# A change to a kernel

A Trainium2 kernel in Tile. Each change is traced through the code before it is run; then its result is given, and at the end why.

## The inputs

From the reference program:

~~~python
D_MODEL = 1024
BATCH = 1
SEQ = 256
DEPTH = 1
HEAD_DIM = 64
NSA_KV_GROUPS = 2
NSA_HEADS = (D_MODEL // 2) // HEAD_DIM
NSA_HPG = NSA_HEADS // NSA_KV_GROUPS
NSA_WIDTH = NSA_HEADS * HEAD_DIM
NSA_BRANCHES = 3
CMP_BLOCK = 32
CMP_STRIDE = 16
CMP_HIDDEN = 256
SEL_BLOCK = 64
SEL_TOPN = 16
WINDOW = 512
DIFF_QK_DIM = 64
DIFF_V_DIM = 2 * DIFF_QK_DIM
DIFF_HEADS = (D_MODEL - NSA_WIDTH) // DIFF_V_DIM
DIFF_WIDTH = DIFF_HEADS * DIFF_V_DIM
MIX_WIDTH = NSA_WIDTH + DIFF_WIDTH
N_ATTN_HEADS = NSA_HEADS + DIFF_HEADS
OFF_NSA_KV = NSA_WIDTH
OFF_NSA_GATE = OFF_NSA_KV + NSA_BRANCHES * 2 * NSA_KV_GROUPS * HEAD_DIM
OFF_DIFF_Q = OFF_NSA_GATE + NSA_HEADS * NSA_BRANCHES
OFF_DIFF_K = OFF_DIFF_Q + DIFF_HEADS * 2 * DIFF_QK_DIM
OFF_DIFF_V = OFF_DIFF_K + DIFF_HEADS * 2 * DIFF_QK_DIM
IN_COLS = OFF_DIFF_V + DIFF_WIDTH
REL_BUCKETS = 32
REL_MAX_DIST = 128
PEER_HEADS = 8
PEER_NKEYS = 128
PEER_EXPERTS = PEER_NKEYS ** 2
PEER_TOPK = 16
PEER_QDIM = 256
QBLOCK = 128
def setup_inputs(seed: int = 0) -> dict:
    key = jax.random.key(seed)
    ks = jax.random.split(key, 22)
    f32 = jnp.float32
    L, D = DEPTH, D_MODEL
    def nrm(k, shape, sd):
        return sd * jax.random.normal(k, shape, f32)
    return {
        'x': nrm(ks[0], (BATCH, SEQ, D), 1.0),
        'c': nrm(ks[1], (BATCH, D), 1.0),
        'rel_bias': nrm(ks[2], (REL_BUCKETS, N_ATTN_HEADS), 0.5),
        'ada_w': nrm(ks[3], (L, D, 6 * D), 0.5 * D ** -0.5),
        'ada_b': nrm(ks[4], (L, 6 * D), 0.02),
        'norm1_g': 1.0 + nrm(ks[5], (L, D), 0.02),
        'norm2_g': 1.0 + nrm(ks[6], (L, D), 0.02),
        'w_in': nrm(ks[7], (L, D, IN_COLS), D ** -0.5),
        'w_out': nrm(ks[8], (L, MIX_WIDTH, D), MIX_WIDTH ** -0.5),
        'cmp_pos': nrm(ks[9], (L, 2, CMP_BLOCK, HEAD_DIM), 0.02),
        'cmp_w1': nrm(ks[10], (L, 2, CMP_BLOCK * HEAD_DIM, CMP_HIDDEN), (CMP_BLOCK * HEAD_DIM) ** -0.5),
        'cmp_w2': nrm(ks[11], (L, 2, CMP_HIDDEN, HEAD_DIM), CMP_HIDDEN ** -0.5),
        'lam_q1': nrm(ks[12], (L, DIFF_QK_DIM), 0.1),
        'lam_k1': nrm(ks[13], (L, DIFF_QK_DIM), 0.1),
        'lam_q2': nrm(ks[14], (L, DIFF_QK_DIM), 0.1),
        'lam_k2': nrm(ks[15], (L, DIFF_QK_DIM), 0.1),
        'diff_subln_g': 1.0 + nrm(ks[16], (L, DIFF_V_DIM), 0.02),
        'peer_wq': nrm(ks[17], (L, D, PEER_HEADS * PEER_QDIM), D ** -0.5),
        'peer_sub_keys': nrm(ks[18], (L, 2, PEER_NKEYS, PEER_QDIM // 2), (PEER_QDIM // 2) ** -0.5),
        'peer_u': nrm(ks[19], (L, PEER_EXPERTS, D), D ** -0.5),
        'peer_v': nrm(ks[20], (L, PEER_EXPERTS, D), 1.0),
        'final_g': 1.0 + nrm(ks[21], (D,), 0.02),
    }
def setup_inputs(seed=0):
    import zlib
    import numpy as np
    out = dict(_drawn_inputs(seed))
    spreads = {}
    factors = {'norm1_g': 4.566,
     'cmp_pos': 22.009,
     'lam_q1': 2.972,
     'lam_q2': 21.916,
     'diff_subln_g': 19.554,
     'final_g': 7.544,
     'norm2_g': 3.745}
    for name, (base, spread) in spreads.items():
        noise = np.random.default_rng([zlib.crc32(name.encode()), seed]).standard_normal(out[name].shape)
        drawn = base * np.exp(spread * noise) if base else spread * noise
        out[name] = __import__('jax').numpy.asarray(drawn.astype(out[name].dtype))
    for name, factor in factors.items():
        out[name] = (out[name] * factor).astype(out[name].dtype)
    return out
~~~

## The kernel

This version passes the check below. Parts that the changes do not touch are left out, as marked.

~~~python
import math
from contextlib import ExitStack
import numpy as np
import concourse.bacc as bacc
import concourse.bass as bass
import concourse.tile as tile
from concourse import mybir
from concourse._compat import with_exitstack
from concourse.bass_utils import run_bass_kernel_spmd
from concourse.masks import make_identity
F32 = mybir.dt.float32
F32R = mybir.dt.float32r
BF16 = mybir.dt.bfloat16
F16 = mybir.dt.float16
U32 = mybir.dt.uint32
I32 = mybir.dt.int32
AF = mybir.ActivationFunctionType
ALU = mybir.AluOpType
AX = mybir.AxisListType
PSUM = bass.MemoryType.PSUM
P = 128
D = 1024
CHUNKS = "dq3 q0 ck dq0 dk0 q2 dk1 cv k0 dk2 dq2 q3 k1 dk3 dq1 q1".split()
ORDER = """
# ... lines 25 to 32 left out
KD = 8
T = 256
EPS = 1e-6
NEG = -1e30
LAM_INIT = 0.8 - 0.6 * math.exp(0.0)
NCMP = 15
PH = 8
TK = 16
NT = 8
LAST = 3
@with_exitstack
def block_kernel(ctx: ExitStack, tc: tile.TileContext, I, out):
    nc = tc.nc
    V, S, G, PE = nc.vector, nc.scalar, nc.gpsimd, nc.tensor
    keep = ctx.enter_context(tc.tile_pool(name="keep", bufs=1))
    raw_pool = ctx.enter_context(tc.tile_pool(name="raw", bufs=5))
    hl_pool = ctx.enter_context(tc.tile_pool(name="hl", bufs=3))
    dram = ctx.enter_context(tc.tile_pool(name="dram", bufs=1, space=bass.MemoryType.DRAM))
    def load(src, n=D, pool=None, name="raw", **kw):
        t = (pool or raw_pool).tile([P, D], F32, name=name, **kw)
        nc.sync.dma_start(t[:, :n], src)
        return t
    def split(src, hi, lo, eng=None):
        S.copy(hi, src)
        return (eng or V).tensor_sub(lo, src, hi.bitcast(F32))
    def split_tile(t, n=D, eng=None):
        hi = hl_pool.tile([P, D], F32R, name="w_hi")
        lo = hl_pool.tile([P, D], F32R, name="w_lo")
        split(t[:, :n], hi[:, :n], lo[:, :n], eng)
        return hi, lo
    def load_split(src, n=D, eng=None, first=False):
        if first:
            with tc.high_priority(offset=None if first is True else first):
                return split_tile(load(src, n), n, eng)
        return split_tile(load(src, n), n, eng)
    def mm3(ps, w, m, start, stop):
        PE.matmul(ps, w[0], m[0], start=start, stop=False)
        PE.matmul(ps, w[0], m[1], start=False, stop=False)
        PE.matmul(ps, w[1], m[0], start=False, stop=stop)
    h2_stack = ExitStack()
    h2_pool = h2_stack.enter_context(tc.tile_pool(name="h2p", bufs=1, side="right"))
    h2all = h2_pool.tile([P, 2, KD, T], F32R, name="h2")
    h2 = (h2all[:, 0], h2all[:, 1])
    h2d = dram.tile([P, 2, KD, T], F32, name="h2d")
    ident = keep.tile([P, P], F32, name="ident")
    make_identity(nc, ident)
    mod = keep.tile([P, 48], F32, name="mod")
    x2d = dram.tile([2, P, D], F32, name="x2d")
    ph1 = ExitStack()
    one = ph1.enter_context(tc.tile_pool(name="one", bufs=1))
    sm = ph1.enter_context(tc.tile_pool(name="sm", bufs=4))
    pst = ph1.enter_context(tc.tile_pool(name="pst", bufs=2, space=PSUM))
    psp = ph1.enter_context(tc.tile_pool(name="psp", bufs=2, space=PSUM))
    early_stack = ExitStack()
    early = early_stack.enter_context(tc.tile_pool(name="early", bufs=1))
    def bank(tag):
        return (pst if tag == "tr" else psp).tile([P, 512], F32, name=tag)
    rms_ones = one.tile([P, P], F32, name="rms_ones")
    V.memset(rms_ones, 1.0 / D)
    eps_t = one.tile([P, 1], F32, name="eps_t")
# ... lines 93 to 95 left out
    c_row = early.tile([1, D], F32, name="c_row")
    nc.sync.dma_start(c_row, I["c"][None, :])
    cond = one.tile([P, D], F32, name="cond")
    xT = one.tile([P, KD, T], F32, name="xT")
    rows = one.tile([P, 65], F32, name="rows")
    nc.scalar.dma_start(rows, I["rows"])
    n1, n2, ada_b, subg = rows[:, 0:8], rows[:, 8:16], rows[:, 16:64], rows[:, 64:65]
    cmpc = one.tile([P, 544], F32, name="cmpc")
    pos = cmpc[:, 0:32].rearrange("p (a b) -> p a b", a=2)
    w2 = cmpc[:, 32:544].rearrange("p (a b c) -> p a b c", a=2, b=2)
    th = early.tile([P, D], F32, name="th")
    def ada_load(ct):
        w = early.tile([P, D], F32, name="adaw", bufs=4)
        nc.sync.dma_start(w, I["ada_w"][ct])
        return w
    def ada_sum(ct, w):
        return V.tensor_tensor_reduce(out=w, in0=w, in1=cond, scale=D / 2, scalar=0.0,
                               op0=ALU.mult, op1=ALU.add, accum_out=mod[:, ct:ct + 1])
    def ada_bias(lo, hi):
        V.tensor_add(mod[:, lo:hi], mod[:, lo:hi], ada_b[:, lo:hi])
    ss = bank("tr")
    sq1 = early.tile([P, KD, T], F32, name="sq1")
    rstd1 = early.tile([P, T], F32, name="rstd1")
    bias = one.tile([P, 12, T], F32, name="bias")
    rowmask = one.tile([P, 1], F32, name="rowmask")
    V.memset(rowmask, 1.0)
    V.memset(rowmask[0:31], 0.0)
    nlam = one.tile([P, 1], F32, name="nlam")
    subs = one.tile([P, 1], F32, name="subs")
    hflat = early.tile([P, 1348], F32, name="small")
# ... lines 126 to 130 left out
    R = 32
    fdr = dram.tile([12, R, 384], F32, name="fdr")
    def late_loads():
        nc.sync.dma_start(cmpc, I["cmp_small"])
        nc.sync.dma_start(hflat[:, 1024:1280], I["lam"].partition_broadcast(P))
        nc.gpsimd.dma_start(fdr, fsb[:, None, :].to_broadcast([12, R, 384]))
    def bias_sum():
        fps = bank("tr")
        PE.matmul(fps[:12, :384], buckets[:, 384:396], buckets[:, 0:384], start=True, stop=True)
        S.copy(fsb, fps[:12, :384])
    def bias_load():
        for a in range(P // R):
            nc.gpsimd.dma_start(bias[a * R:(a + 1) * R],
                                bass.AP(tensor=fdr.tensor, offset=fdr.offset + 127 - a * R,
                                        ap=[[383, R], [384 * R, 12], [1, T]]))
    def lambdas():
        for i in range(2):
            V.tensor_tensor_reduce(out=lj, in0=lam[:, 2 * i], in1=lam[:, 2 * i + 1], scale=1.0, scalar=0.0,
                                   op0=ALU.mult, op1=ALU.add, accum_out=ls[:, i:i + 1])
        S.activation(ls[:, 0:2], ls[:, 0:2], AF.Exp)
        V.tensor_sub(nlam, ls[:, 1:2], ls[:, 0:1])
        V.tensor_scalar_add(nlam, nlam, -LAM_INIT)
        V.tensor_scalar_mul(subs, subg, 1.0 - LAM_INIT)
    def norm_split(x, scale, rstd, shift, hi, lo, pool):
        t = pool.tile([P, T], F32, name="nrm", bufs=2)
        V.scalar_tensor_tensor(t, x, scale, rstd, ALU.mult, ALU.mult)
        S.activation(hi, t, AF.Identity, bias=shift)
        V.scalar_tensor_tensor(lo, t, shift, hi.bitcast(F32), ALU.add, ALU.subtract)
    pend_ada = iter(range(16, 40))
    mark = []
    def more_ada(fence=False):
        ct = next(pend_ada, None)
        if ct is None:
            return
        w = wk.tile([P, D], F32, name="adal", bufs=3)
        nc.sync.dma_start(w, I["ada_w"][ct])
        if fence and mark:
            with tc.issue_after(mark[-1].ins):
                ada_sum(ct, w)
        else:
            ada_sum(ct, w)
    gs = one.tile([P, KD], F32, name="gs")
    h1 = (one.tile([P, KD, T], F32R, name="h1_hi"), one.tile([P, KD, T], F32R, name="h1_lo"))
    pre = []
    wts = {}
    def k_load(k):
        wts[k] = [load(I["w_inK"][k]), load(I["w_inK2"][k])]
        wts[k, "ada"] = [ada_load(k), ada_load(8 + k)]
    def k_prep(k):
# ... lines 180 to 183 left out
        hl = [early.tile([P, D], F32R, name=f"wb{l}", bufs=2) for l in range(2)]
# ... lines 185 to 188 left out
        t = early.tile([P, T], F32, name="nrm", bufs=2)
# ... lines 190 to 193 left out
    def k_mm(k):
        if not pre:
            pre.extend(bank(t) for t in ("mm", "mm", "tr", "tr", "lg", "lg", "o", "o"))
        for i in range(16):
            w, c = (wts[k][0], i * P) if i < 8 else (wts[k][1], (i - 8) * P)
            c = slice(c, c + P)
            mm3(pre[i // 2][:, (i % 2) * T:(i % 2 + 1) * T], (w[0][:, c], w[1][:, c]), (h1[0][:, k], h1[1][:, k]),
                k == 0 and i % 2 == 0, k == KD - 1 and i % 2 == 1)
# ... lines 202 to 233 left out
    wk = ph1.enter_context(tc.tile_pool(name="wk", bufs=2))
    done = set()
    def need(*fs):
        for f in fs:
            if f not in done:
                raise RuntimeError(f"order: {f}")
# ... lines 240 to 257 left out
    ctok = [[wk.tile([P, 512], F32R, name=n, bufs=b).rearrange("p (o b) -> p o b", o=16)
             for n, b in (("e_sb", 8), ("cd", 2))] for kv in range(2)]
    def evac_ctok(kv):
        def f(ps):
            full = wk.tile([P, 512], F32, name="lg_sb", bufs=3).rearrange("p (o b) -> p o b", o=16)
            for g in range(2):
                src = ps[g * 64:(g + 1) * 64].rearrange("p (b o) -> p o b", o=16)
                for half in range(2):
                    pr = slice(64 * half, 64 * half + 64)
                    V.tensor_add(full[pr, :, g * 15:(g + 1) * 15], src[:, :, half:half + 15],
                                 pos[pr, kv, :, None].to_broadcast([64, 16, 15]))
            hi, lo = [x[:, :, 0:30] for x in ctok[kv]]
            return split(full[:, :, 0:30], hi, lo)
        return f
    KH = one.tile([P, 512], F32R, name="KH")
    KL = one.tile([P, 512], F32R, name="KL")
    KC = [one.tile([P, 2, 16], F32R, name=f"KC{l}") for l in range(2)]
    def evac_key(i):
        def f(ps):
            sl = slice(256 * i, 256 * i + 256)
            return split(ps, KH[:, sl], KL[:, sl])
        return f
    def put_query(ps, q):
        S.activation(q[0], ps, AF.Copy, scale=-0.125)
        return V.scalar_tensor_tensor(q[1], ps, -0.125, q[0].bitcast(F32), ALU.mult, ALU.subtract)
    Q = [None] * 4
    def evac_query(i):
        def f(ps):
            Q[i] = [wk.tile([P, T], F32R, name=f"q{i}{l}", bufs=1) for l in range(2)]
            return put_query(ps, Q[i])
        return f
    def qk(q, k, pr, ts, outs):
        for i, (x, y) in enumerate(((0, 0), (0, 1), (1, 0))):
            for out, rhs in zip(outs, k[y]):
                PE.matmul(out, q[x][pr, ts], rhs, start=i == 0, stop=i == 2)
    vst = [one.tile([P, 2, 2, 64], F32, name=f"vst{t}") for t in range(2)]
    gate = [one.tile([P, 24], F32, name=f"gate{t}") for t in range(2)]
    dvt = [None, None]
    def evacA(t, ps):
        pv = ps[:, 0:256].rearrange("p (b g d) -> p b g d", b=2, g=2)
        S.copy(vst[t], pv)
        S.activation(gate[t], ps[:, 256:280], AF.Exp, scale=-1.0)
        V.tensor_scalar_add(gate[t], gate[t], 1.0)
        V.reciprocal(gate[t], gate[t])
        if t == 1:
            done.add("nA")
    def evacB(t, ps):
        dvt[t] = wk.tile([P, 512], F32, name="cd")
        S.copy(dvt[t], ps)
        if t == 1:
            done.add("nB")
    vbd = [one.tile([P, 256], F32, name=f"vbd{g}") for g in range(2)]
    pcz = [one.tile([P, 8, 32], F32, name=f"pcz{t}") for t in range(2)]
    for z in vbd + pcz:
        G.memset(z, 0.0)
    hidT = [one.tile([P, 2, 32], F32, name=f"hidT{kv}") for kv in range(2)]
    def cmp_gen():
        for kv in range(2):
# ... lines 316 to 323 left out
            hd = wk.tile([32, 256], F32, name="hd", bufs=1)
# ... lines 325 to 353 left out
    def logits_softmin(ps, b, lg, e, mcol, scol):
        mark.append(V.tensor_tensor_reduce(out=lg, in0=ps, in1=b, scale=1.0, scalar=3.0e38,
                                           op0=ALU.add, op1=ALU.min, accum_out=mcol))
        S.activation(e, lg, AF.Exp, bias=mcol, scale=-1.0, accum_out=scol)
    def nsa_c(t):
# ... lines 359 to 366 left out
        cl = sm.tile([P, 8, 16], F32, name="cl")[:, :, 0:ncm]
        mc = sm.tile([P, 8], F32, name="mc")
        sc = sm.tile([P, 8], F32, name="sc")
# ... lines 370 to 386 left out
    def nsa_p(g, t):
# ... lines 388 to 392 left out
        mcol = sm.tile([P, 4, 2], F32, name="mcol")
        scol = sm.tile([P, 4, 2], F32, name="scol")
# ... lines 395 to 397 left out
        for h in range(4):
# ... lines 399 to 402 left out
            lg = wk.tile([P, 512], F32, name="lg_sb", bufs=3)
            e = wk.tile([P, 512], F32, name="e_sb", bufs=8)
# ... lines 405 to 411 left out
        rc = sm.tile([P, 4, 2], F32, name="rc")
# ... lines 413 to 428 left out
    def nsa_o(g, t):
# ... lines 430 to 436 left out
        ptc = wk.tile([P, P], F32, name="ptc", bufs=1)
        S.copy(ptc, tp[:, 0:P])
        blocks = [(b, sb) for b in range(2) for sb in range(t + 1)]
        for bi, (b, sb) in enumerate(blocks):
# ... lines 441 to 444 left out
            pt = wk.tile([P, 512], F32, name="pt", bufs=3)
# ... lines 446 to 452 left out
        on = wk.tile([P, T], F32, name="on", bufs=1)
        S.copy(on, o)
        yield
        tp = bank("tr")
        for i in range(2):
            PE.transpose(tp[:, i * P:(i + 1) * P], on[:, i * P:(i + 1) * P], ident)
        split(tp[:, 0:T].rearrange("p (k t) -> p k t", k=2), mixed[0][:, 2 * g:2 * g + 2, ts],
              mixed[1][:, 2 * g:2 * g + 2, ts])
        done.add(("o", g, t))
        yield
    DQ = [None] * 4
    DK = [None] * 4
    p01 = [None] * 4
    def evac_dq(h):
        def f(ps):
            DQ[h] = [wk.tile([P, T], F32R, name=f"dq{l}", bufs=4) for l in range(2)]
            return put_query(ps, DQ[h])
        return f
    def evac_dk(h):
        def f(ps):
            DK[h] = [wk.tile([P, T], F32R, name=f"dk{l}", bufs=4) for l in range(2)]
            return split(ps, DK[h][0], DK[h][1])
        return f
    def diff_soft(h):
        pd = wk.tile([P, 384], F32, name="pd", bufs=4)
        p01[h] = (pd[:, 0:128], pd[:, 128:384])
        mcol = sm.tile([P, 2, 2], F32, name="dm")
        scol = sm.tile([P, 2, 2], F32, name="ds")
        cols = (slice(256, 384), slice(0, 256))
        es = []
        for m in range(2):
            lps = bank("lg")
            e = wk.tile([P, 512], F32, name="e_sb", bufs=8)
            lg = wk.tile([P, 512], F32, name="lg_sb", bufs=3)
            es.append(e)
            pr = slice(64 * m, 64 * m + 64)
            for t in (1, 0):
                qk(DQ[h], [(DK[h][i][pr, :128 * (t + 1)],) for i in range(2)], pr, slice(t * P, (t + 1) * P),
                   (lps[:, cols[t]],))
            yield
            for t in (1, 0):
                sl = cols[t]
                logits_softmin(lps[:, sl], bias[:, 8 + h, 128 * (1 - t):256], lg[:, sl], e[:, sl],
                               mcol[:, m, t:t + 1], scol[:, m, t:t + 1])
            yield
        rc = sm.tile([P, 2, 2], F32, name="drc")
        V.reciprocal(rc, scol)
        V.tensor_scalar_mul(rc[:, 1], rc[:, 1], nlam)
        for t in (1, 0):
            sl = cols[t]
            S.activation(es[1][:, sl], es[1][:, sl], AF.Copy, scale=rc[:, 1, t:t + 1])
            mark.append(V.scalar_tensor_tensor(p01[h][t], es[0][:, sl], rc[:, 0, t:t + 1], es[1][:, sl], ALU.mult, ALU.add))
        done.add(("ds", h))
        yield
    def diff_out(t):
        need(*[("ds", h) for h in range(4)], "nB")
        ops = bank("o")
        pts = []
        for h in range(4):
            tp = bank("tr")
            for sb in range(t + 1):
                PE.transpose(tp[:, sb * P:(sb + 1) * P], p01[h][t][:, sb * P:(sb + 1) * P], ident)
            pt = wk.tile([P, T], F32, name="dpt")
            S.copy(pt[:, :(t + 1) * P], tp[:, :(t + 1) * P])
            pts.append(pt)
            if h % 2:
                yield
                for i in (h - 1, h):
                    for sb in range(t + 1):
                        PE.matmul(ops[:, i * P:(i + 1) * P], pts[i][:, sb * P:(sb + 1) * P],
                                  dvt[sb][:, i * P:(i + 1) * P], start=sb == 0, stop=sb == t)
        yield
        od = wk.tile([P, 512], F32, name="od", bufs=1)
        rd = sm.tile([P, 4], F32, name="rd")
        for h in range(4):
            S.activation(od[:, h * P:(h + 1) * P], ops[:, h * P:(h + 1) * P], AF.Square, accum_out=rd[:, h:h + 1])
        S.activation(rd, rd, AF.Sqrt, bias=eps_t, scale=1.0 / P)
        V.reciprocal(rd, rd)
        mark.append(V.tensor_mul(od.rearrange("p (h d) -> p h d", h=4), ops.rearrange("p (h d) -> p h d", h=4),
                                 rd[:, :, None].to_broadcast([P, 4, P])))
        yield
        ts = slice(t * P, (t + 1) * P)
        tp = bank("tr")
        for h in range(4):
            PE.transpose(tp[:, h * P:(h + 1) * P], od[:, h * P:(h + 1) * P], ident)
        tv = tp.rearrange("p (h t) -> p h t", h=4)
        S.activation(mixed[0][:, 4:8, ts], tv, AF.Copy, scale=subs)
        V.scalar_tensor_tensor(mixed[1][:, 4:8, ts], tv, subs, mixed[0][:, 4:8, ts].bitcast(F32),
                               ALU.mult, ALU.subtract)
        yield
    wo_acc = [None] * 4
    ALLO = [("o", g, t) for g in range(2) for t in range(2)]
    WO = (("mm",), ("mm",), ("lg",), ("lg", "o"))
    def w_out_part(dp, kh, tags):
        if kh == 0:
            need(*ALLO)
            if len(tags) == 1:
                t = bank(tags[0])
                wo_acc[dp] = [t[:, 0:T], t[:, T:2 * T]]
            else:
                wo_acc[dp] = [bank(tag)[:, 0:T] for tag in tags]
        own = len(tags) > 1
        hi, lo = load_split(I["w_out"][dp, kh], D, V if (dp, kh) == (2, 1) else G)
        for n, (a, k) in enumerate((a, k) for a in range(2) for k in range(4)):
            c = slice(k * 256 + a * P, k * 256 + a * P + P)
            mm3(wo_acc[dp][a], (hi[:, c], lo[:, c]), (mixed[0][:, kh * 4 + k], mixed[1][:, kh * 4 + k]),
                kh == 0 and k == 0 and (own or a == 0), kh == 1 and k == 3 and (own or a == 1))
            if n == 3 and (own or kh == 0):
                yield
        yield
    evacs = dict(k=evac_key, c=lambda i: evac_ctok(i), q=evac_query, dq=evac_dq, dk=evac_dk)
    for i, n in enumerate(CHUNKS):
        f = evac_ctok("kv".index(n[1])) if n[0] == "c" else evacs[n[:-1]](int(n[-1]))
        mark.append(f(pre[i // 2][:, (i % 2) * T:(i % 2 + 1) * T]))
    man.close()
    def item(n):
        if n[:2] == "ds":
            return diff_soft(int(n[2]))
        if n[:2] == "do":
            return diff_out(int(n[2]))
        if n == "nA":
            return projN("w_inA", 280, 3, evacA)
        if n == "nB":
            return projN("w_inB", 512, 2, evacB)
        if n == "cmp":
            return cmp_gen()
        h = int(n[1])
        if n[0] == "c":
            return nsa_c(h)
        if n[0] == "p":
            return nsa_p(h, int(n[2]))
        if n[0] == "o":
            return nsa_o(h, int(n[2]))
        if n[0] == "w":
            return w_out_part(h, 0, WO[h])
        raise ValueError(n)
    items = {}
    for n in ORDER:
        if n in ("ada", "adf"):
            more_ada(n == "adf")
        else:
            if n not in items:
                items[n] = item(n)
            next(items[n], None)
    for steps in items.values():
        for _ in steps:
            pass
    for _ in range(24):
        more_ada()
    ada_bias(16, 40)
    gs2 = one.tile([P, KD], F32, name="gs2")
    V.scalar_tensor_tensor(gs2, mod[:, 32:40], 1.0, n2, ALU.add, ALU.mult)
    x2 = xT
    ss = bank("tr")
    sqs = []
    def ss_mm():
        dt, sqt = sqs.pop(0)
        PE.matmul(ss[:, :T], rms_ones, sqt, start=dt == 5, stop=dt == KD - 1)
    for dp in range(4):
        wo = w_out_part(dp, 1, WO[dp])
        for a in range(2):
            next(wo, None)
            dt = 2 * dp + a
            V.scalar_tensor_tensor(x2[:, dt], wo_acc[dp][a], mod[:, 16 + dt:17 + dt], xT[:, dt],
                                   ALU.mult, ALU.add)
            sqt = wk.tile([P, T], F32, name="sqd", bufs=3)
            if dt < KD - 1:
                S.activation(sqt, x2[:, dt], AF.Square)
            else:
                V.tensor_mul(sqt, x2[:, dt], x2[:, dt])
            if dt == 0:
                acc = sqt
            elif dt < 6:
                V.tensor_add(sqt, sqt, acc)
                acc = sqt
                if dt == 5:
                    sqs.append((dt, sqt))
            else:
                sqs.append((dt, sqt))
            if len(sqs) > 2:
                ss_mm()
    while sqs:
        ss_mm()
    rstd2 = one.tile([P, T], F32, name="rstd2")
    S.activation(rstd2, ss[:, :T], AF.Sqrt, bias=eps_t)
    V.reciprocal(rstd2, rstd2)
    for t in range(2):
        xr = wk.tile([P, D], F32, name="adal", bufs=3)
        for half in range(2):
            tp = bank(("mm", "lg")[t])
            for q in range(4):
                PE.transpose(tp[:, q * P:(q + 1) * P], x2[:, half * 4 + q, t * P:(t + 1) * P], ident)
            S.copy(xr[:, half * 512:(half + 1) * 512], tp)
        nc.gpsimd.dma_start(x2d[t], xr)
    for k in range(KD):
        norm_split(x2[:, k], gs2[:, k:k + 1], rstd2, mod[:, 24 + k:25 + k], h2[0][:, k], h2[1][:, k], wk)
    ph1.close()
    GS = 2.0 ** 15
    NJ = 128
    HJ = 72
    st0_pool = ctx.enter_context(tc.tile_pool(name="stash0", bufs=1))
    st = [st0_pool.tile([P, HJ, T], F32, name="st0")]
    SU, SH, SW, SV = 2.0 ** 13, 2.0 ** 8, 2.0 ** -3, 2.0 ** 9
    NCHK = 3 * NJ + 2
    LIM = 2.0 ** 16
    keep2 = ctx.enter_context(tc.tile_pool(name="keep2", bufs=1))
    kT = keep2.tile([P, 2, T, 2], F16, name="kT")
    gT = keep2.tile([P, 2, T, 2], F16, name="gT")
    iota = keep2.tile([P, P], F16, name="iota")
    iota16 = keep2.tile([P, TK], F32, name="iota16")
    chk = keep2.tile([P, NCHK], F32, name="chk")
    V.memset(chk, 0.0)
    bad_flag = keep2.tile([1, 1], I32, name="bad_flag")
    h16 = [keep2.tile([P, KD, T], F16, name=f"h16{l}") for l in range(2)]
    def split16(src, hi, lo, scale, i):
        S.activation(hi, src, AF.Copy, scale=scale)
        V.scalar_tensor_tensor(lo, src, scale, hi, ALU.mult, ALU.subtract, accum_out=chk[:, i:i + 1])
    def load_split16(src, scale, i):
        with tc.high_priority(offset=None):
            t = load(src)
            hl = hl_pool.tile([P, D], F32R, name=("w_hi", "w_lo")[i % 2]).bitcast(F16)
            split16(t, hl[:, 0:D], hl[:, D:2 * D], scale, i)
        return hl[:, 0:D], hl[:, D:2 * D]
    def split_h():
        nc.scalar.dma_start(h2d, h2all.bitcast(F32))
        for k in range(0, KD, 4):
            ks = slice(k, k + 4)
            hs, ls = (x[:, ks].bitcast(F32) for x in h2)
            S.activation(h16[0][:, ks], hs, AF.Copy, scale=SH)
            d = tk.tile([P, 4, T], F32, name="hd", bufs=1)
            V.scalar_tensor_tensor(d, hs, SH, h16[0][:, ks], ALU.mult, ALU.subtract)
            i = 3 * NJ + k // 4
            V.scalar_tensor_tensor(h16[1][:, ks], ls, SH, d, ALU.mult, ALU.add, accum_out=chk[:, i:i + 1])
            yield
    pg = ctx.enter_context(tc.tile_pool(name="pg", bufs=2, space=PSUM))
    ps_u = ExitStack()
    pu = ps_u.enter_context(tc.tile_pool(name="pu", bufs=3, space=PSUM))
    tk_stack = ExitStack()
    tk = tk_stack.enter_context(tc.tile_pool(name="tk", bufs=2))
    tk1 = tk_stack.enter_context(tc.tile_pool(name="tk1", bufs=1))
    act_box = []
    done_j = [0]
    gated = [0]
    def u_step(j, half):
        if half:
            hi, lo = load_split16(I["peer_u"][j], SU, j)
        else:
            hi, lo = load_split(I["peer_u"][j], D, G if alive and j % 3 == 2 else V, True)
        h = h16 if half else h2
        scale = 1.0 / (SU * SH) if half else 1.0
        if j < NJ - 1:
            ps = pu.tile([P, T], F32, name="up")
        else:
            ps = pg.tile([P, NT, P], F32, name="gps").rearrange("p a b -> p (a b)")[:, 0:T]
        for k in range(KD):
            c = slice(k * P, (k + 1) * P)
            mm3(ps, (hi[:, c], lo[:, c]), (h[0][:, k], h[1][:, k]), k == 0, k == KD - 1)
        w, n = st[j // HJ][:, j % HJ], gated[0] if j < HJ else 0
        if n:
            act = act_box[0].tile([P, T], F32, name="act")
            S.activation(act[:, 0:n], ps[:, 0:n], AF.Gelu_apprx_tanh, scale=scale)
            V.tensor_mul(w[:, 0:n], act[:, 0:n], w[:, 0:n])
        if n < T:
            S.activation(w[:, n:T], ps[:, n:T], AF.Gelu_apprx_tanh, scale=scale)
    iota_i = tk1.tile([P, P], I32, name="iota_i")
    G.iota(iota_i, pattern=[[1, P]], base=0, channel_multiplier=0)
    V.tensor_copy(iota, iota_i)
    V.tensor_copy(iota16, iota_i[:, 0:TK])
    sk = tk1.tile([P, 2, P], F32, name="sk")
    nc.scalar.dma_start(sk, I["peer_sub_keys"])
    sv = [tk1.tile([P, 2, PH, TK], F32, name=f"sv{t}") for t in range(2)]
    si = [tk1.tile([P, 2, PH, TK], U32, name=f"si{t}") for t in range(2)]
    best = [tk1.tile([P, PH, TK], F32, name=f"best{t}") for t in range(2)]
    bpos = [tk1.tile([P, PH, TK], U32, name=f"bpos{t}") for t in range(2)]
    def top16(vals, tmp, vout, iout):
        V.max(vout[:, 0:8], vals)
        V.max_index(iout[:, 0:8], vout[:, 0:8], vals)
        V.match_replace(tmp, vout[:, 0:8], vals, -3.0e38)
        V.max(vout[:, 8:16], tmp)
        V.max_index(iout[:, 8:16], vout[:, 8:16], tmp)
    def topk_gen():
        for h in range(PH):
            qs = {}
            def wq(p):
                hi, lo = load_split(I["peer_wq"][2 * h + p], D, G if p else V, True)
                ps = pu.tile([P, T], F32, name="up")
                for k in range(KD):
                    c = slice(k * P, (k + 1) * P)
                    mm3(ps, (hi[:, c], lo[:, c]), (h2[0][:, k], h2[1][:, k]), k == 0, k == KD - 1)
                qs[p] = tk.tile([P, T], F32, name="qT")
                (S.copy if h >= 1 else V.tensor_copy)(qs[p], ps)
            def sub_scores(p):
                sps = pg.tile([P, NT, P], F32, name="gps").rearrange("p a b -> p (a b)")[:, 0:256]
                sps = sps.rearrange("p (a b) -> p a b", a=2)
                for t in range(2):
                    PE.matmul(sps[:, t], qs[p][:, t * P:(t + 1) * P], sk[:, p], start=True, stop=True)
                sub = tk.tile([P, 2, P], F32, name="sub", bufs=4)
                S.copy(sub, sps)
                for t in range(2):
                    tmp = tk.tile([P, P], F32, name="tmp")
                    top16(sub[:, t], tmp, sv[t][:, p, h], si[t][:, p, h])
            for f, p in ((wq, 0), (wq, 1), (sub_scores, 0), (sub_scores, 1)):
                f(p)
                yield
            for t in range(2):
                cand = tk.tile([P, TK, TK], F32, name="cand")
                V.tensor_add(cand, sv[t][:, 0, h, :, None].to_broadcast([P, TK, TK]),
                             sv[t][:, 1, h, None, :].to_broadcast([P, TK, TK]))
                cv = cand.rearrange("p a b -> p (a b)")
                tmp = tk.tile([P, TK * TK], F32, name="tmp2")
                top16(cv, tmp, best[t][:, h], bpos[t][:, h])
                yield
        for t in range(2):
            g = tk.tile([P, PH, TK], F32, name="g", bufs=1)
            V.tensor_sub(g, best[t], best[t][:, :, 0:1].to_broadcast([P, PH, TK]))
            S.activation(g, g, AF.Exp)
            gsum = tk.tile([P, PH], F32, name="gsum")
            V.tensor_reduce(gsum, g, axis=AX.X, op=ALU.add)
            V.reciprocal(gsum, gsum)
            V.tensor_mul(g, g, gsum[:, :, None].to_broadcast([P, PH, TK]))
            yield
            ab = tk.tile([P, 2, PH * TK], F32, name="ab", bufs=1)
            pi = tk.tile([P, PH * TK], U32, name="pi", bufs=1)
            bp = bpos[t].rearrange("p h k -> p (h k)")
            V.tensor_scalar(pi, bp, 4, None, ALU.logical_shift_right)
            V.tensor_copy(ab[:, 0], pi)
            V.tensor_scalar(pi, bp, 15, None, ALU.bitwise_and)
            V.tensor_copy(ab[:, 1], pi)
            sif = tk.tile([P, 2, PH, TK], F32, name="sif", bufs=1)
            V.tensor_copy(sif, si[t])
            ij = tk.tile([P, 2, PH * TK], F32, name="ij", bufs=1)
            yield
            for p in range(2):
                eq = tk.tile([P, PH * TK, TK], BF16, name="eq", bufs=1)
                e4 = eq.rearrange("p (h k) a -> p h k a", h=PH)
                parts = [slice(i * PH // 2, (i + 1) * PH // 2) for i in range(2)]
                flat = [slice(i.start * TK, i.stop * TK) for i in parts]
                n = PH // 2
                for s in flat:
                    V.tensor_tensor(eq[:, s], iota16[:, None, :].to_broadcast([P, n * TK, TK]),
                                    ab[:, p, s, None].to_broadcast([P, n * TK, TK]), ALU.is_equal)
                yield
                for s in parts:
                    V.tensor_mul(e4[:, s], e4[:, s], sif[:, p, s, None, :].to_broadcast([P, n, TK, TK]))
                yield
                for s in flat:
                    V.tensor_reduce(ij[:, p, s], eq[:, s], axis=AX.X, op=ALU.add)
                yield
            for _ in range(9):
                yield
            ts = slice(t * P, (t + 1) * P)
            for n in range(2):
                tps = pg.tile([P, NT, P], F32, name="gps").rearrange("p a b -> p (a b)")[:, 0:256].rearrange("p (a b) -> p a b", a=2)
                PE.transpose(tps[:, 0], ij[:, n], ident)
                S.copy(kT[:, n, ts], tps[:, 0, :, None].to_broadcast([P, P, 2]))
            yield
            tps = pg.tile([P, NT, P], F32, name="gps").rearrange("p a b -> p (a b)")[:, 0:256].rearrange("p (a b) -> p a b", a=2)
            PE.transpose(tps[:, 0], g.rearrange("p h k -> p (h k)"), ident)
            gp2 = tps[:, 0, :, None].to_broadcast([P, P, 2])
            S.activation(gT[:, 0, ts], gp2, AF.Copy, scale=GS)
            V.scalar_tensor_tensor(gT[:, 1, ts], gp2, GS, gT[:, 0, ts], ALU.mult, ALU.subtract)
            yield
    gp_box = []
    def pairs(x):
        return x.rearrange("p t (a b) -> p t a b", b=2)
    def g_build(t0, half):
        gp = gp_box[0]
        j0, n = half * HJ, (HJ, NJ - HJ)[half]
        def onehot(i, x, j0):
            m = x.shape[2]
            four = [P, NT, m // 2, 2]
            io = iota[:, j0:j0 + m].rearrange("p (a b) -> p a b", b=2)[:, None].to_broadcast(four)
            V.tensor_tensor(pairs(x), io, kT[:, i, t0:t0 + NT, None, :].to_broadcast(four), ALU.is_equal)
        A = gp.tile([P, NT, P], F16, name="A")
        onehot(0, A, 0)
        B, Bl = (gp.tile([P, NT, HJ], F16, name=x)[:, :, 0:n] for x in ("B", "Bl"))
        onehot(1, B, j0)
        for i, x in ((1, Bl), (0, B)):
            V.tensor_mul(pairs(x), pairs(B), gT[:, i, t0:t0 + NT, None, :].to_broadcast([P, NT, n // 2, 2]))
        return A, (B, Bl)
    def g_apply(half, j, t0, A, Bg):
        n = Bg[0].shape[2]
        ps = pg.tile([P, NT, P], F32, name="gps")
        for q in range(NT):
            for i in range(2):
                PE.matmul(ps[:, q, 0:n], A[:, q], Bg[i][:, q], start=i == 0, stop=i == 1)
        pv = ps.rearrange("p t j -> p j t")
        w = st[half][:, :, t0:t0 + NT]
        m = min(j, n)
        V.tensor_mul(w[:, 0:m], pv[:, 0:m], w[:, 0:m])
        if m < n:
            S.copy(w[:, m:n], pv[:, m:n])
    def g_all(half):
        prev = None
        for t0 in range(0, T, NT):
            cur = g_build(t0, half)
            yield
            if prev is not None:
                g_apply(half, done_j[0], *prev)
                if half == 0:
                    gated[0] = t0
            prev = (t0, *cur)
            yield
        g_apply(half, done_j[0], *prev)
        yield
    steps = 2 * (T // NT) + 1
    def paced(gen, i, n):
        pump(gen, min(steps, (i + 1) * steps // n) - min(steps, i * steps // n))
    def pump(gen, n):
        for _ in range(n):
            try:
                next(gen)
            except StopIteration:
                return False
        return True
    def chain(*gens):
        for g in gens:
            yield from g
# ... lines 871 to 873 left out
    for j in range(NJ):
        if not alive and gg is None:
            tk_stack.close()
            st1_pool = ctx.enter_context(tc.tile_pool(name="stash1", bufs=1))
            st.append(st1_pool.tile([P, NJ - HJ, T], F32, name="st1"))
            act_stack = ExitStack()
            act_box.append(act_stack.enter_context(tc.tile_pool(name="actp", bufs=2)))
            h2_stack.close()
            gp_stack = ExitStack()
            gp_box.append(gp_stack.enter_context(tc.tile_pool(name="gp", bufs=2, side="right", reuse_waits="tile")))
# ... lines 884 to 892 left out
    w_pool = ctx.enter_context(tc.tile_pool(name="wp", bufs=LAST))
    def outputs(half, gg):
        inner = ExitStack()
        py = inner.enter_context(tc.tile_pool(name="py", bufs=1, space=PSUM))
        if not half:
            wl_pool = inner.enter_context(tc.tile_pool(name="wl", bufs=LAST, side="right"))
        yps = [[py.tile([P, 512], F32, name=f"y{t}{n}") for n in range(2)] for t in range(2)]
        def v_prep(j):
            w = st[j // HJ][:, j % HJ]
            wt = w_pool.tile([P, T], F32R, name="wt")
            if half:
                hl = load_split16(I["peer_v"][j], SV, NJ + j)
                wt = wt.bitcast(F16)
                wt = wt[:, 0:T], wt[:, T:2 * T]
                split16(w, *wt, SW, 2 * NJ + j)
            else:
                hl = load_split(I["peer_v"][j], D, V, True)
                wt = wt, wl_pool.tile([P, T], F32R, name="wl")
                split(w, *wt)
            return hl, wt
        def v_mm(j, t, prep):
            (hi, lo), (whi, wlo) = prep
            ts = slice(t * P, (t + 1) * P)
            for w, m, first, last in ((whi, hi, True, False), (whi, lo, False, False), (wlo, hi, False, True)):
                for n in range(2):
                    ns = slice(n * 512, (n + 1) * 512)
                    PE.matmul(yps[t][n], w[:, ts], m[:, ns], start=j == 0 and first, stop=j == NJ - 1 and last)
        def v_step(j):
            p = v_prep(j)
            for t in range(2):
                v_mm(j, t, p)
# ... lines 924 to 928 left out
        def scratch(i, n=1):
            return scr[:, i * D:(i + n) * D]
# ... lines 931 to 939 left out
        def tail_prep():
# ... lines 941 to 946 left out
            for k in range(KD):
                dg = scratch(6)[:, k * P:(k + 1) * P]
                V.tensor_scalar_mul(dg, ident, mod[:, 40 + k:41 + k])
                gps = pg.tile([P, NT, P], F32, name="gps").rearrange("p a b -> p (a b)")[:, 0:512]
                PE.matmul(gps[:, :P], ones, dg, start=True, stop=True)
                S.activation(gf[:, k * P:(k + 1) * P], gps[:, :P], AF.Copy, scale=1.0 / (GS * SW * SV if half else GS))
                yield
        tp_gen = tail_prep()
# ... lines 955 to 967 left out
        def v_last(t, n, prep):
            ts = slice(t * P, (t + 1) * P)
            ns = slice(n * 512, (n + 1) * 512)
            for i, ((hi, lo), (whi, wlo)) in enumerate(prep):
                for w, m, end in ((whi, hi, False), (whi, lo, False), (wlo, hi, i == LAST - 1)):
                    PE.matmul(yps[t][n], w[:, ts], m[:, ns], start=False, stop=end)
        def all_fit():
            ok = scratch(2)[:, 0:NCHK]
            V.tensor_mul(ok, chk, chk)
            V.tensor_scalar(ok, ok, LIM * LIM, None, ALU.is_lt)
            col = scratch(2)[:, NCHK:NCHK + 1]
            V.tensor_reduce(col, ok, axis=AX.X, op=ALU.min)
            ps = pg.tile([P, NT, P], F32, name="gps").rearrange("p a b -> p (a b)")[0:1, 0:1]
            PE.matmul(ps, col, ones[:, 0:1], start=True, stop=True)
            V.tensor_scalar(bad_flag, ps, P - 0.5, None, ALU.is_lt)
# ... lines 983 to 1009 left out
    with tc.If(rv > 0):
        again = ExitStack()
        pu = again.enter_context(tc.tile_pool(name="pu", bufs=2, space=PSUM))
        gated[0] = 0
        h2_pool = again.enter_context(tc.tile_pool(name="h2p", bufs=1, side="right"))
        h2all = h2_pool.tile([P, 2, KD, T], F32R, name="h2")
# ... lines 1016 to 1021 left out
        gp_box[0] = again.enter_context(tc.tile_pool(name="gp", bufs=2, side="right"))
# ... lines 1023 to 1028 left out
def bucket_onehot():
    m = np.arange(384)
    d = 255 - m
    n = np.maximum(d, 0)
    nf = np.maximum(n, 1).astype(np.float32)
    large = 16 + (np.log(nf / np.float32(16)) / np.float32(math.log(8.0)) * np.float32(16)).astype(np.int32)
    b = np.where(n < 16, n, np.minimum(large, 31))
    o = np.zeros((64, 384), np.float32)
    dd = d >= 0
    o[b[dd], m[dd]] = -1.0
    o[32, ~dd] = -1.0
    return o
def layouts(a):
# ... lines 1042 to 1052 left out
    def colsT(w, c0):
        return w[:, c0:c0 + P].reshape(KD, P, P).transpose(1, 0, 2).reshape(P, D)
    def colsK(cols, w=w):
        return np.concatenate([w[:, c0:c0 + P].reshape(KD, P, P) for c0 in cols], axis=2)
# ... lines 1057 to 1071 left out
    w2 = np.tile(a["cmp_w2"][0].reshape(2, 2, P, 64).transpose(2, 0, 1, 3), (1, 1, 1, 2))
# ... lines 1073 to 1080 left out
def kernel(**inputs):
    arrays = layouts({k: np.asarray(v) for k, v in inputs.items()})
    nc = bacc.Bacc("TRN2", target_bir_lowering=False, num_devices=1)
    I = {k: nc.dram_tensor(f"in_{k}_dram", a.shape, mybir.dt.from_np(a.dtype), kind="ExternalInput").ap()
         for k, a in arrays.items()}
    out = nc.dram_tensor("out_0_dram", (T, D), F32, kind="ExternalOutput").ap()
    with tile.TileContext(nc) as tc:
        block_kernel(tc, I, out)
    r = run_bass_kernel_spmd(nc, [{f"in_{k}_dram": a for k, a in arrays.items()}], core_ids=[0])
    return np.asarray(r.results[0]["out_0_dram"]).reshape(1, T, D)
~~~

## The check

Each version is built for the chip and then run in the instruction-level simulator with its race detector on. The run must end, and the outputs must be finite and agree with the reference within bounds. A version can fail by a data race, a semaphore race, a deadlock, NaN or inf, wrong values, a read of memory that it has not written, or a refusal by the build. The simulator fills memory that was never written with NaN and refuses most reads of bytes that still belong to an earlier tile. Tile gives a tile its slot at its first write; tiles of one tag take their slots in the order in which the code first writes them, while other ready work may be reordered; a deadlock over slots is found when the kernel is built.

## Change 1, to the kernel above

~~~diff
--- before.py
+++ after.py
@@ -652,7 +652,7 @@
     HJ = 72
     st0_pool = ctx.enter_context(tc.tile_pool(name="stash0", bufs=1))
     st = [st0_pool.tile([P, HJ, T], F32, name="st0")]
-    SU, SH, SW, SV = 2.0 ** 13, 2.0 ** 8, 2.0 ** -3, 2.0 ** 9
+    SU, SH, SW, SV = 2.0 ** 13, 2.0 ** 8, 2.0 ** -3, 2.0 ** 25
     NCHK = 3 * NJ + 2
     LIM = 2.0 ** 16
     keep2 = ctx.enter_context(tc.tile_pool(name="keep2", bufs=1))
~~~

### Trace

1. There is one hunk with one line. `SV` goes from 2.0 ** 9 to 2.0 ** 25; `SU`, `SH`, `SW` are unchanged. `SV` is used in `load_split16(I["peer_v"][j], SV, NJ + j)` and in `scale=1.0 / (GS * SW * SV if half else GS)` for `gf`. The buffers reached are the `w_hi`/`w_lo` slots bitcast to F16, `chk` columns NJ + j, banks `y00`..`y11`, and `gf`. No tile shape, tag, slot count, semaphore or index changes.

2. Sizes of the values. `'peer_v': nrm(ks[20], (L, PEER_EXPERTS, D), 1.0)` is a unit normal, and `peer_v` is absent from `factors`. There are 16384 * 1024 = 16.8 million elements, so the largest is about 5.4. Before: 5.4 * 512 = 2760, well inside fp16's 65504. After: 2^25 = 33554432, so any element above 65504 / 33554432 = 0.00195 in size overflows. About 99.8% of the elements do.

3. Trips of the fast V loop. For j = 0, the middle j = 64 and the last, j = 127, each tile takes the same route: `load_split16` reads `peer_v[j]` as F32 [128, 1024], then `S.activation(hi, src, AF.Copy, scale=scale)` writes F16. A typical element 1.0 becomes 3.36e7, which fp16 cannot hold; the IEEE conversion gives inf. The Trainium skill does not say whether this write saturates instead. Column NJ + j runs from 128 to 255, inside `NCHK` = 386.

4. The lower half. `V.scalar_tensor_tensor(lo, src, scale, hi, ALU.mult, ALU.subtract, accum_out=chk[:, i:i + 1])` computes 3.36e7 - inf = -inf, and +inf for a negative element. A row of 1024 has both signs, so the sum into `chk` meets -inf plus inf, which is NaN. If the cast saturated at 65504, `lo` would be about 3.35e7, saturate too, and the sum would be around 1e9.

5. Does the guard catch this? `V.tensor_mul(ok, chk, chk)` gives NaN (or about 1e18 in the saturating case). `V.tensor_scalar(ok, ok, LIM * LIM, None, ALU.is_lt)` compares with 2^32; a NaN compares false, so 0. `ALU.min` over the row leaves 0, assuming all lines feed it as printed. The matmul with `ones` sums `col` over partitions, giving about 0, and `V.tensor_scalar(bad_flag, ps, P - 0.5, None, ALU.is_lt)` yields 1. So `with tc.If(rv > 0)` is entered.

6. Could the second run then repair the output? It reopens `pu`, `h2all` and `gp`, and the printed non-half branches use `load_split(I["peer_v"][j], D, V, True)` and the scale 1.0 / GS, where `SV` is absent. Lines 1016 to 1021 and 1023 to 1028 are left out, as are those that write the output. By the printed lines the final output can be finite and right, so wrong values are not shown.

7. What happens before the guard is read? `PE.matmul(yps[t][n], w[:, ts], m[:, ns], ...)` multiplies `whi` by `hi` = inf and by `lo` = -inf. The products of both signs accumulate in one bank, so `yps` becomes NaN already during j = 0. The guard acts only after the V loop; nothing in `v_step` skips the products. Nonfinite values therefore arise on the way on every schedule, provided the cast gives inf. The base version reaches no such value with these inputs.

8. The other use of `SV`. GS * SW * SV = 2^15 * 2^-3 * 2^25 = 2^37; its inverse 7.3e-12 is a normal fp32 number. Before it was 2^21. The scaling is consistent with the new `SV`, so `gf` is finite and the mismatch suspicion closes at that line.

9. Space, races, deadlock: tile requests, access ranges and instruction counts of the fast pass are unchanged. The conditional block was already built in the passing version, although its body is now executed; its hidden parts leave its runtime behaviour unverified.

10. Weighing. The certain fact is the overflow of almost every scaled `peer_v` element, giving inf at the ScalarE write, -inf or inf at `lo`, and NaN in `chk` and `yps`. The fallback may replace the output, and this makes a pass possible if intermediate nonfinite values are tolerated. The forecast is that inf on the way, at the first `hi` of `peer_v`, is met before the fallback can act.

Verdict before the run: it produces NaN or inf (chance of passing: 37 in 100).

### Result

The version produced NaN or inf.

~~~text
NonfiniteError: w_hi_8205 has 130876 nonfinite elements, 99.8504638671875%
~~~

## Trying a fix

Step 3 found this fault. `w_hi_8205` is a `w_hi` tile holding a scaled `peer_v` half: 130876 of its 128 * 1024 = 131072 elements are nonfinite, the printed 99.85%. The repair must choose `SV` so that the largest element, about 5.4, stays below 65504.

~~~diff
--- before.py
+++ after.py
@@ -653,5 +653,5 @@
     st0_pool = ctx.enter_context(tc.tile_pool(name="stash0", bufs=1))
     st = [st0_pool.tile([P, HJ, T], F32, name="st0")]
-    SU, SH, SW, SV = 2.0 ** 13, 2.0 ** 8, 2.0 ** -3, 2.0 ** 25
+    SU, SH, SW, SV = 2.0 ** 13, 2.0 ** 8, 2.0 ** -3, 2.0 ** 13
     NCHK = 3 * NJ + 2
     LIM = 2.0 ** 16
~~~

`SV` stays sixteen times above its old value, yet 5.4 * 8192 is about 44200, inside fp16. Each `lo` is a rounding remainder of at most 16, so even 1024 of them sum to at most 16384, below `LIM`. `gf` divides by 2^25 through the same name. The remaining risk is a left-out line that assumes the old size of `yps`; fp32 has ample range, so a pass is very likely. Chance of passing: 95 in 100.

The patched version passed the check.

The pass confirms that the checker meets no nonfinite value at `SV = 2.0 ** 13`. That `gf` follows `SV` is read from its printed scale; the pass does not show which of the two passes wrote the output. The 131072 elements of the message are the fp16 elements of `hi`, the first half of the `w_hi` tile, which has twice as many when read as fp16. The patch cures the overflow by keeping `peer_v` inside fp16. It gives up twelve of the sixteen doublings that the change added; the next power of two, 2^14, would put an element of about 5.4 near 88500, above 65504. No other printed scale needs mending. The patched version was not run on a chip.

## Why change 1 failed

The rule comes from the message: the checker can refuse a tile that holds nonfinite values during the run, whatever a later guard would do. The message does not say whether it looks at the write or at the next read. Before the change, `SV = 2.0 ** 9` kept the largest scaled element near 2765, inside fp16.

For a chip the harm is unclear. The guard appears meant to discard such a fast pass, and the printed slow branches do not use `SV`. How VectorE compares or reduces NaN was not tested, and the failing version was not run on a chip.

The trace in hindsight. The forecast was right. Step 3 decided it, with the threshold and share of step 2, and both hold. Step 3 left open whether the cast saturates; in the simulator it does not. Steps 4, 5 and 7 describe later events (`lo`, `chk`, `yps`, the flag) that the message does not show, and step 4's saturating figure is a guess. Step 7's "The guard acts only after the V loop" and step 6's view of the second pass rest on left-out lines. The patched version does not settle whether NaN in `chk` raises the flag, or whether the second pass would have repaired the output.

To carry over. When a scale before an fp16 write changes, multiply it by the input's typical and largest size and compare with 65504. A later overflow guard with a fallback does not help if the checker refuses nonfinite values before the guard is reached.
